# A change to a kernel

A Trainium2 kernel in raw Bass. Each change is traced through the code before it is run; then its result is given, and at the end why.

## The inputs

From the reference program:

~~~python
D_MODEL = 2048
BATCH = 1
SEQ = 256
DEPTH = 1
DEC_BATCH = 8
DEC_SEQ = 1
PAST_LEN = 2048
PAGE_SIZE = 128
F32 = jnp.float32
HEAD_DIM = 128
RET_HEADS = D_MODEL // (2 * HEAD_DIM)
NSA_HEADS = D_MODEL // (2 * HEAD_DIM)
NSA_KV_HEADS = 2
RET_W = RET_HEADS * HEAD_DIM
NSA_W = NSA_HEADS * HEAD_DIM
KV_W = NSA_KV_HEADS * HEAD_DIM
MIX_W = RET_W + NSA_W
RET_CHUNK = 128
RET_ROPE_THETA = 10000.0
ROPE_THETA = 500000.0
ROT_DIM = HEAD_DIM // 4
CMP_BLOCK = 64
SEL_TOPK = 16
WINDOW = 512
WIN_Q_BLOCK = 128
SEL_Q_BLOCK = 64
N_GROUPS = 4
EXPERTS_PER_GROUP = 8
N_EXPERTS = N_GROUPS * EXPERTS_PER_GROUP
EXPERT_TOPK = 2
D_EXPERT = 512
MOE_BLOCK = 128
LN_EPS = 1e-5
GN_EPS = 1e-5
NEG = -1e30
DEEPNORM_ALPHA = (2 * DEPTH) ** 0.25
DEEPNORM_BETA = (8 * DEPTH) ** -0.25
SPLITS = (RET_W, RET_W, RET_W, RET_W, NSA_W, KV_W, KV_W, KV_W, KV_W, KV_W, KV_W, NSA_HEADS * 3)
IN_W = sum(SPLITS)
kernel_name = 'retnet_nsa_hymba_hmoe_deepnorm_step'
~~~

The reference program's inputs, by name, type and shape:

~~~text
x_prompt: float32 [1, 256, 2048]
x_sample: float32 [8, 1, 2048]
cache_cmp_k: float32 [1, 160, 128, 2, 128]
cache_cmp_v: float32 [1, 160, 128, 2, 128]
cache_sel_k: float32 [1, 160, 128, 2, 128]
cache_sel_v: float32 [1, 160, 128, 2, 128]
cache_win_k: float32 [1, 8, 512, 2, 128]
cache_win_v: float32 [1, 8, 512, 2, 128]
state_ret: float32 [1, 8, 8, 128, 128]
page_table: int32 [8, 16]
w_in: float32 [1, 2048, 6680]
w_cmp_k: float32 [1, 64, 128]
w_cmp_v: float32 [1, 64, 128]
ret_gn_g: float32 [1, 1024]
w_o: float32 [1, 2048, 2048]
ln1_g: float32 [1, 2048]
ln1_b: float32 [1, 2048]
w_group: float32 [1, 2048, 4]
b_group: float32 [1, 4]
w_expert: float32 [1, 2048, 32]
b_expert: float32 [1, 32]
w_gate: float32 [1, 32, 2048, 512]
w_up: float32 [1, 32, 2048, 512]
w_down: float32 [1, 32, 512, 2048]
ln2_g: float32 [1, 2048]
ln2_b: float32 [1, 2048]
~~~

## The kernel

This version passes the check below. Parts that the changes do not touch are left out, as marked.

~~~python
from contextlib import ExitStack
import numpy as np
import concourse.bass as bass
from concourse import mybir
F32 = mybir.dt.float32
I32 = mybir.dt.int32
ALU = mybir.AluOpType
F32R = mybir.dt.float32r
ACT = mybir.ActivationFunctionType
AX_X = mybir.AxisListType.X
P = 128
D = 2048
KT = D // P
NP_TOK, NS_TOK = 256, 8
T = NP_TOK + NS_TOK
TOK = ((0, 128), (128, 128), (256, 8))
DH = 128
H = 8
# ... lines 19 to 24 left out
CHUNK = 512
# ... lines 26 to 31 left out
BS = 32
NOVER = 2 * T // BS
N_FIRST, WIDE_AT = 2, (9, 16)
N_WIDE = len(WIDE_AT)
NB = NE + N_WIDE
POSITION = tuple(e for e in range(NE) for _ in range(1 + (e in WIDE_AT)))
FIRST_BLOCK = tuple(POSITION.index(e) for e in range(NE))
BY_RANK = WIDE_AT + tuple(e for e in range(N_FIRST, NE) if e not in WIDE_AT) + tuple(range(N_FIRST))
# ... lines 40 to 46 stand in the diff
SCALE = DH ** -0.5
ALPHA = 2.0 ** 0.25
NEG = -1e30
EPS = 1e-5
RET_SCALE = DH ** -0.5
def _rope_table(pos, rot, theta):
# ... lines 53 to 55 left out
def _layout(parts):
    at, places = 0, {}
    for name, a in parts:
# ... lines 59 to 61 left out
    for name, a in parts:
        table[:a.shape[0], places[name][0]:places[name][0] + a.shape[1]] = a
    return table, places
def constants():
# ... lines 66 to 78 left out
    prompt = [
        ("ident", np.eye(P)), ("dmask", dmask), ("causal", causal),
# ... lines 81 to 86 left out
        ("eps", np.full((P, 1), EPS)),
# ... lines 88 to 90 left out
    router = [
        ("ident", np.eye(P)), ("eps", np.full((P, 1), EPS)),
# ... lines 93 to 109 left out
    sample = [
        ("own", eye8), ("own_add", (eye8 - 1.0) * -NEG),
# ... lines 112 to 116 left out
        ("earlier", np.tile((b33[None] < b33[:, None]).reshape(1, -1) * 1.0, (16, 1))),
# ... lines 118 to 129 left out
    def link(self, ins):
        ins.then_inc(self.sem, 1)
        self.k += 1
        self.eng.wait_ge(self.sem, self.value())
# ... lines 134 to 158 left out
SLOT = 4 * CHUNK
NSLOT = 17
# ... lines 161 to 169 left out
FRONT_SLOTS = 3
# ... lines 171 to 181 left out
def phase_f(nc, block, a, o, m, sem):
    arena, ps, ft, cst = m.arena, m.ps, m.xt, m.cst
    _, CP = constants()[0]
    c_ = lambda n, r=P: cst[0:r, CP[n][0]:CP[n][0] + CP[n][1]]
    ident = c_("ident")
    take = Taker(arena, 0, KVC)
    ring = take(FRONT_SLOTS, KT, 2 * DH)
# ... lines 189 to 209 left out
    stats, agg, rstd = take(2, 2, 6), take(2, 2, 2), take(2, 2)
# ... lines 211 to 219 left out
    S = {n: sem(n) for n in names.split()}
# ... lines 221 to 234 left out
    def _(sp):
        for pair, col in enumerate(GROUP_COLS):
# ... lines 237 to 240 left out
            if pair == 0:
                for part in range(4):
                    k4 = slice(4 * part, 4 * part + 4)
                    sp.dma_start(x[:, k4, :], a["x_t"].rearrange("p (k t) -> p k t", k=KT)[:, k4, :]).then_inc(loaded[part], 16)
                    sp.dma_start(ring[:, 0, k4, :], w_in[:, k4, col:col + 2 * DH]).then_inc(loaded[part], 16)
                continue
            for part in (0, 1):
                k8 = slice(8 * part, 8 * part + 8)
                sp.dma_start(ring[:, pair % FRONT_SLOTS, k8, :], w_in[:, k8, col:col + 2 * DH]).then_inc(w_full[pair % FRONT_SLOTS][part], 16)
# ... lines 250 to 255 left out
    def _(pool):
        pool.memset(zero, 0.0).then_inc(S["zero_ready"], 1)
        pool.memset(w_gl, 0.0).then_inc(S["zero_ready"], 1)
        for g in (0, 1):
            src = a["page_table"][4 * g:4 * g + 4, :].rearrange("s n -> (s n)").unsqueeze(1).unsqueeze(2)
            pool.dma_start(page_of[:, g:g + 1], src.broadcast_to([64, 2, 1])).then_inc(S["rows_in"], 16)
# ... lines 262 to 295 left out
        pool.tensor_copy(m.runs.rearrange("p d (h f) -> p d h f", h=H),
                         ident.rearrange("p (f d) -> p d f", d=ND).unsqueeze(2).broadcast_to([P, ND, H, P // ND])).then_inc(S["s_spread"], 1)
# ... lines 298 to 305 left out
    def _(act):
        A = nc.scalar
# ... lines 308 to 311 left out
        def tok_out(p):
            act.wait_ge(S["k_tok"], p + 1)
            A.copy(tok[:, p], ps[:, 2 + p % 2, :].rearrange("p (t c) -> p t c", t=2)).then_inc(S["tok_in"], 1)
# ... lines 315 to 318 left out
        def take_tile(n):
            act.wait_ge(S["tile_done"], n + 1)
            bank = ps[:, n % 2, 0:T]
            if n < 4:
                A.copy(kt[:, n // 2, n % 2], bank).then_inc(S["a_free"], 1)
            elif n < 6:
                A.copy(ck_t[:, n % 2], bank).then_inc(S["a_free"], 1)
            elif n < Q_TILE:
# ... lines 327 to 329 left out
                A.copy(v_t[:, n % 2], bank[:, 0:NP_TOK]).then_inc(S["a_free"], 1)
            elif n < R_TILE:
# ... lines 332 to 334 left out
                A.copy(q_t[:, i % 3], bank).then_inc(S["a_free"], 1)
            else:
                r, j = (n - R_TILE) // 8, (n - R_TILE) % 8
                h = 2 * r + j % 2
                if j in (4, 5):
# ... lines 340 to 342 left out
                    A.copy(rv_t[:, j % 2], bank[:, 0:NP_TOK]).then_inc(S["a_free"], 1)
                elif j in (6, 7):
# ... lines 345 to 347 left out
                    A.activation(rg_t[:, j % 2], bank[:, 0:NP_TOK], ACT.Silu).then_inc(S["a_free"], 1)
# ... lines 349 to 357 left out
        def retained(h):
# ... lines 359 to 361 left out
            A.activation(k_dec[:, u], ps[:, 2 + u, 256:512].rearrange("p (t d) -> p t d", t=2), ACT.Copy,
                         scale=c_("k_dec")[:, h:h + 1]).then_inc(S["r_kv"], 1)
        for n in range(N_TILES + 3):
            if n == 2:
                act.wait_ge(S["gl_in"], 16)
                act.wait_ge(S["zero_ready"], 2)
                A.copy(w_gl[:, :, 0:NGL], gl_packed.rearrange("p (k n) -> p k n", k=KT)).then_inc(S["gl_wide"], 1)
# ... lines 369 to 376 left out
            if n in (14, 20):
                out, src = (("s_wk", "win_k"), ("s_wv", "win_v"))[n // 20]
                dst = o[out].rearrange("a s t k d -> (a s) t (k d)")
                act.dma_start(dst[:, 0:WIN - 1, :], a[src][:, 1:WIN, :]).then_inc(S["win_moved"], 16)
            if n == 10:
                act.wait_ge(S["c4_ready"], 1)
                A.copy(kc4, ps[:, 4, 0:8].rearrange("p (k b) -> p k b", k=KV))
                A.copy(vc4[0:4, :], ps[0:4, 4, 256:512]).then_inc(S["c4_in"], 1)
            if n == 12:
                act.wait_ge(S["gl_done"], 1)
                A.copy(gl_sb, ps[:, 4, 0:T]).then_inc(S["gl_ev"], 1)
# ... lines 388 to 397 left out
            if Q_TILE + 3 <= n < R_TILE + 3:
                act.wait_ge(S["n_pt"], n - Q_TILE - 2)
                A.copy(prob_t[:, 0:512], ps[:, 4, :]).then_inc(S["a_pt"], 1)
# ... lines 401 to 409 left out
            if Q_TILE + 3 <= n < R_TILE + 3:
                i = n - Q_TILE - 3
                act.wait_ge(S["n_o"], i + 1)
                A.copy(ft[:, H + i, 0:NP_TOK], ps[:, 7, 0:NP_TOK]).then_inc(S["n_out"], 1)
            if n >= R_TILE + 6:
                r, j = (n - R_TILE) // 8, (n - R_TILE) % 8
                if j in (6, 7):
                    h = 2 * r + j - 6
                    act.wait_ge(S["r_var"], h + 1)
                    A.activation(rstd[:, h % 2], agg[:, h % 2, :, 1], ACT.Sqrt, bias=c_("eps")).then_inc(S["r_std"], 1)
        act.wait_ge(S["s_rows"], 1)
        A.copy(rows[0:64, 0:2, :], ps[0:64, 2, 128:384].rearrange("p (g d) -> p g d", g=2))
        A.copy(rows[0:32, 2, :], ps[0:32, 2, 384:512]).then_inc(S["s_rows_in"], 1)
        act.wait_ge(S["gate_out"], 16)
    @block.vector
    def _(v):
        done = m.dve = Counter(v, m.dve_done)
# ... lines 427 to 435 left out
        def rope_full(n):
# ... lines 437 to 441 left out
            bank = ps[:, n % 2, 0:T]
# ... lines 443 to 445 left out
            v.sem_inc(S["v_free"], 1)
            v.tensor_tensor(by_head(G_RK if is_k else G_RQ)[:, h], r_tmp[0][:, NP_TOK:T], r_tmp[1][:, NP_TOK:T], ALU.add)
            done.link(v.tensor_tensor(out[:, 0:NP_TOK], r_tmp[0][:, 0:NP_TOK], r_tmp[1][:, 0:NP_TOK], ALU.add))
            v.sem_inc(S["r_k" if is_k else "r_q"], 1)
# ... lines 450 to 462 left out
        def shares(i):
# ... lines 464 to 475 left out
            v.sem_inc(S["n_prob"], 1)
# ... lines 477 to 485 left out
        def normed(h):
            u = h % 2
            v.wait_ge(S["r_o"], h + 1)
            bank = ps[:, 4 + u]
# ... lines 490 to 500 left out
            v.tensor_scalar(o_n[:, u, 1], o1[:, u], agg[:, u, 1, 0:1], rstd[:, u, 1:2], ALU.subtract, ALU.mult).then_inc(S["r_on"], 1)
# ... lines 502 to 517 left out
        def pool_sum(u):
# ... lines 519 to 523 left out
            v.sem_inc(S["gath_free"], 1)
            if g:
                v.sem_inc(S["wsl_free"], 1)
# ... lines 527 to 589 left out
        v.sem_inc(S["pooled"], 1)
    @block.tensor
    def _(pe):
        def half(n, part):
# ... lines 594 to 599 left out
            cols = slice(n % 2 * DH, n % 2 * DH + DH)
# ... lines 601 to 725 left out
        def sample_rows():
# ... lines 727 to 730 left out
            pe.transpose(ps[0:32, 2, 3 * P:4 * P], s_t[:, G_KVW, 0:32], ident).then_inc(S["s_rows"], 1)
# ... lines 732 to 793 left out
def phase_s(nc, block, a, o, m, sem):
    arena, ps, xt, ident, tr = m.arena, m.ps, m.xt, m.cst[:, 0:P], m.s_t
# ... lines 796 to 830 left out
    S = {n: sem(n) for n in names.split()}
# ... lines 832 to 916 left out
    def _(act):
        A = nc.scalar
        def exps(h):
            act.wait_ge(S["s_nm"], h + 1)
            A.activation(prob[:, h, :], prob[:, h, :], ACT.Exp, bias=nm[:, h, 0:1], accum_out=sums[:, h, 0:1])
            A.activation(probw[:, h, :], probw[:, h, :], ACT.Exp, bias=nm[:, h, 1:2], accum_out=sums[:, h, 1:2]).then_inc(S["s_exp"], 1)
        def turned_probs(h):
            act.wait_ge(S["s_pt"], h + 1)
            A.copy(pt[:, h], ps[:, h, :].rearrange("p (j r) -> p j r", j=4)).then_inc(S["s_pt_a"], 1)
        def keep_out(q):
            act.wait_ge(S["s_vst"], 2 * q + 2)
            A.copy(outs[:, 2 * q:2 * q + 2, :], ps[:, 4 + q, :].rearrange("p (b d) -> p b d", b=2)).then_inc(S["s_out_a"], 1)
        for i in range(2 * NS_TOK):
            if i >= 2:
                act.wait_ge(S["s_scored"], i - 1)
            for c in range(5):
                n = 5 * i + c
                act.wait_ge(S["s_turned"], n + 1)
                A.copy(keys_t[:, i % 2, c], ps[:, 5 + n % 3, :]).then_inc(S["s_keys"], 1)
            if i == 1:
                act.wait_ge(S["s_kct"], 1)
                A.copy(kct.rearrange("p a b -> p (a b)"), ps[:, 3, :]).then_inc(S["s_kct_in"], 1)
            if i == 1:
                act.wait_ge(S["s_v"], 1)
                A.copy(v_row[:, 0:4].rearrange("p s e -> p (s e)"), ps[:, 4, :]).then_inc(S["s_v_in"], 1)
                A.copy(v_row[:, 4:8].rearrange("p s e -> p (s e)"), ps[:, 1, :]).then_inc(S["s_v_in"], 1)
            if i == 2:
                act.wait_ge(S["s_cmax"], 1)
                A.activation(prob_c[0:64, :], prob_c[0:64, :], ACT.Exp, bias=cn[0:64], accum_out=csum[0:64]).then_inc(S["s_cexp"], 1)
# ... lines 946 to 953 left out
        A.activation(std[0:64, :], agg[0:64, 1:2], ACT.Sqrt, bias=m.cst[0:64, CP["eps"][0]:CP["eps"][0] + 1]).then_inc(S["s_std"], 1)
        keep_out(2)
        act.wait_ge(S["s_ft"], 1)
        A.copy(xt[:, 0:H, NP_TOK:T], ps[:, 2, 256:320].rearrange("p (s h) -> p h s", h=H)).then_inc(S["s_ftin"], 1)
        act.wait_ge(S["s_ot"], 1)
        A.copy(xt[:, H:2 * H, NP_TOK:T], ps[:, 0, 0:64].rearrange("p (s h) -> p h s", h=H)).then_inc(S["s_fin"], 1)
# ... lines 960 to 962 left out
    def _(v):
        done = m.dve
        def own_columns(bank, row):
            own = s_("heads")[:, 56:64].unsqueeze(1).broadcast_to([P, 64, H])
# ... lines 967 to 997 left out
        def shares(h):
# ... lines 999 to 1034 left out
        own_add, own = s_("own_add", 64).unsqueeze(2), s_("own", 64).unsqueeze(2)
# ... lines 1036 to 1063 left out
        done.link(v.tensor_tensor(eqt[0:16], eqt[0:16], s_("earlier", 16).rearrange("p (a b) -> p a b", a=NBLK + 1), ALU.mult))
# ... lines 1065 to 1100 left out
    def _(pe):
# ... lines 1102 to 1129 left out
        def turn_peaks(h):
            pe.wait_ge(S["s_peak"], h + 1)
            pe.transpose(ps[0:2, 3, 0:P], mx[:, h, :], ident).then_inc(S["s_mxt"], 1)
        def turn_back(h):
            pe.wait_ge(S["s_top"], h + 1)
            pe.transpose(ps[:, 3, 404:406], m_row[0:2, :], ident[0:2, 0:2]).then_inc(S["s_back"], 1)
        def totals(h):
            pe.wait_ge(S["s_exp"], h + 1)
            pe.matmul(ps[:, 3, 408:410], s_("same_row"), sums[:, h, :], start=True, stop=True).then_inc(S["s_tot"], 1)
# ... lines 1139 to 1146 left out
        def values(b):
            h, u, i = b // 4, b % 4, NS_TOK + b
            cols = slice((b % 2) * 256, (b % 2) * 256 + 256)
# ... lines 1150 to 1178 left out
        for i in range(2 * NS_TOK + 1):
# ... lines 1180 to 1223 left out
            if i == 12:
                totals(0)
# ... lines 1226 to 1232 left out
        totals(1)
# ... lines 1234 to 1252 left out
def phase_m(nc, a, o, m, sem):
    arena, ps, xt = m.arena, m.ps, m.xt
    _, _, (cr, CR) = constants()
    r_ = lambda n, r=P: m.cr[0:r, CR[n][0]:CR[n][0] + CR[n][1]]
    ident = r_("ident")
    ring = view(arena, 0, NSLOT, SLOT)
    extra_slots = view(arena, LN0, N_EXTRA, SLOT)
    h = view(arena, H0, 3, D)
    ht = view(arena, LN0, KT, T)
    sums_y = view(arena, LN0, 2, D)
# ... lines 1263 to 1265 left out
    agg, rstd, shift, gb_x = lasting(3, 2), lasting(3), lasting(3), lasting(2, KT)
# ... lines 1267 to 1269 left out
    acc_s, ln_rows, same = late(CHUNK), late(2, CHUNK), late(P)
    fin, s_stat, s_mv, s_dev, s_nmean, s_rstd, same_32 = late(2, 4, 6), late(6), late(2), late(1), late(1), late(1), late(BS)
    sm, top = Taker(arena, TMP0, XT0 - 452), Taker(arena, XT0 - 452, XT0 - 68)
    stats = sm(3, KT, 6)
    gb_r, cols = sm(2, KT), sm(2, n_lg)
    spread, lg_t = top(2, n_lg), top(T)
    gb_in = sm(P)
    bias, lg = sm(n_lg), sm(3, n_lg)
# ... lines 1278 to 1283 left out
    both, sums = sm(3, NE), sm(2, NE)
# ... lines 1285 to 1293 left out
    ye = big(D)
    versus, stepped = view(ye, 0, NE, NE), view(ye, 0, len(STEPS), NE)
    ge, listed = view(ye, 0, NOVER, NE), view(ye, NOVER * NE, NE - N_FIRST, NE)
    at_block, in_block, prod = view(ye, 1536, 3, NE), view(ye, 1632, 3, NE), view(ye, 1728, 2, 3, NE)
    sel_t = m.sel_t
    names = (
# ... lines 1300 to 1306 stand in the diff
    wu = a["w_up"].rearrange("e (p k) f -> e p k f", p=P)
    wd = a["w_down"].rearrange("e (u p j) f -> e u p j f", p=P, j=2)
    n_wo = 16
    final_first = n_wo + 12 * (NE - 1)
    def slot_of(c):
# ... lines 1312 to 1332 left out
    def at_slot(s):
        return ring[:, s] if s < NSLOT else extra_slots[:, s - NSLOT]
    def over_pair(j):
        return (("gate", "up")[j // 2 % 2], j // 4 * 2 + j % 2) if j < 8 else ("down", j - 8)
    n_static = n_wo + 12 * NE
    last_use = {slot_of(c): c for c in range(n_static) if slot_of(c) < NSLOT}
# ... lines 1339 to 1348 stand in the diff
        free = (S["used"], last_use[s] + 1) if c < len(spare) else (S["o_used"], c - len(spare) + 1)
        return s, 16 * fills, free
    position = POSITION
    ends_position = [b + 1 == NB or position[b + 1] != position[b] for b in range(NB)]
    held = [b for b in range(NB) if not ends_position[b]]
    n_units = 9
# ... lines 1355 to 1368 left out
    with nc.Block() as block:
# ... lines 1370 to 1373 left out
        def _(sp):
            def one_weight(s, eid, j, landed):
# ... lines 1376 to 1378 left out
                else:
                    src = (wg if what == "gate" else wu)[eid, :, 4 * i:4 * i + 4, :]
                    sp.dma_start(at_slot(s).rearrange("p (k f) -> p k f", k=4), src).then_inc(landed, 16)
            def weight_pair(s, eid, i, landed):
# ... lines 1383 to 1385 left out
                else:
                    src = (wg, wu)[i % 2][eid, :, i // 2 * 8:i // 2 * 8 + 8, :]
                    sp.dma_start(both.rearrange("p (k f) -> p k f", k=8), src).then_inc(landed, 16)
# ... lines 1389 to 1411 left out
            for k, name in enumerate(("ln2_g", "ln2_b")):
                sp.wait_ge(S["used"], last_use[own[k]] + 1)
                sp.dma_start(ln2[k], a[name].broadcast_to([P, D])).then_inc(S["f_ln"], 16)
            n_over = extra(sp)
            def over(i):
                with sp.If(n_over > i):
# ... lines 1418 to 1425 left out
            for half in (0, 1):
                sp.wait_ge(S["f_o"], half + 1)
                cols = slice(half * D // 2, (half + 1) * D // 2)
                sp.dma_start(o["y_p"][0, 0:P, cols], sums_y[:, 0, cols]).then_inc(S["f_st"], 16)
            sp.wait_ge(S["f_so"], 1)
            for c in range(4):
                sp.dma_start(o["y_s"].rearrange("a b d -> (a b) d")[:, c * CHUNK:(c + 1) * CHUNK], acc_s[BS * c:BS * c + NS_TOK, :]
                             ).then_inc(S["f_st"], 16)
            sp.wait_ge(S["f_st"], 16 * 8)
        @block.gpsimd
        def _(pool):
# ... lines 1437 to 1441 left out
            for j, name in enumerate(("ln2_g", "ln2_b")):
                for c in range(4):
                    pool.dma_start(ln_rows[BS * c:BS * c + NS_TOK, j, :], a[name][:, c * CHUNK:(c + 1) * CHUNK].broadcast_to([NS_TOK, CHUNK])
                                   ).then_inc(S["f_lnq"], 16)
        @block.scalar
        def _(act):
            A = nc.scalar
            for part in range(4):
                act.dma_start(ht[:, 4 * part:4 * part + 4, :],
                              a["x_t"].rearrange("p (k t) -> p k t", k=KT)[:, 4 * part:4 * part + 4, :]).then_inc(S[f"c_x{part}"], 16)
                if part == 0:
# ... lines 1453 to 1457 left out
                    act.dma_start(bias, a["b_r"].broadcast_to([P, n_lg])).then_inc(S["c_in"], 16)
            for n in range(KT):
                act.wait_ge(S["c_tr"], n + 1)
                if n == KT - 1:
                    act.wait_ge(S["c_lt"], 1)
                    A.copy(lg_t[0:n_lg, :], ps[0:n_lg, 4, 0:T]).then_inc(S["c_lt_in"], 1)
                    act.wait_ge(S["c_stats"], 1)
                eight = slice(n * P // KT, (n + 1) * P // KT)
                for t in (0, 1):
                    A.copy(in_order(t, P)[:, eight, :], ps[:, 2 + n % 2, t * P:(t + 1) * P].rearrange("p (q k) -> p q k", k=KT))
                A.copy(in_order(2, NS_TOK)[:, eight, :], ps[0:NS_TOK, 2 + n % 2, 2 * P:3 * P].rearrange("p (q k) -> p q k", k=KT)).then_inc(S["c_rows_in"], 1)
            act.wait_ge(S["c_mv"], 1)
            A.activation(rstd, agg[:, :, 1], ACT.Sqrt, bias=r_("eps")).then_inc(S["c_std"], 1)
            act.wait_ge(S["c_h"], 1)
            for t, (t0, n) in enumerate(TOK):
                A.activation(h[0:n, t], h[0:n, t], ACT.Identity, bias=shift[0:n, t:t + 1], scale=rstd[0:n, t:t + 1]).then_inc(S["c_h"], 1)
# ... lines 1474 to 1478 left out
            def gathered(b):
                act.wait_ge(S["d_gath"], b + 1)
                A.copy(xg.rearrange("p k q -> p (k q)"), ps[:, 2, :]).then_inc(S["d_xg"], 1)
# ... lines 1482 to 1484 left out
            def hidden_turned(b):
                act.wait_ge(S["d_ht"], b + 1)
                A.copy(hs.rearrange("p c u s -> p (c u s)"), ps[:, 1, 0:4 * BS]).then_inc(S["d_hs"], 1)
            def gates_turned(n, first, rows):
                act.wait_ge(S["d_turn"], n + 1)
                A.copy(sel_t[first:first + rows, 0:T], ps[0:rows, 5, 0:T]).then_inc(S["d_turned"], 1)
            def outputs(b, first):
                act.wait_ge(*down_done(b))
                for n in range(4):
                    last = A.copy(ye[first:first + BS, n * CHUNK:(n + 1) * CHUNK], ps[BS * n:BS * n + BS, 4, :])
                last.then_inc(S["d_ye"], 1)
            def over(i):
                with act.If(n_over > i):
                    act.wait_ge(S["o_gath"], i + 1)
                    A.copy(xg.rearrange("p k q -> p (k q)"), ps[:, 2, :]).then_inc(S["o_xg"], 1)
                    act.wait_ge(S["o_turn"], i + 1)
                    A.copy(sel_t[64:96, 0:T], ps[0:BS, 5, 0:T]).then_inc(S["o_turned"], 1)
                    act.wait_ge(S["o_used"], 12 * i + 8)
                    A.activation(hb[64:P, :], ps[0:64, 0, 0:2 * P], ACT.Silu).then_inc(S["o_sil"], 1)
                    act.wait_ge(S["o_ht"], i + 1)
                    A.copy(hs.rearrange("p c u s -> p (c u s)"), ps[:, 1, 0:4 * BS]).then_inc(S["o_hs"], 1)
                    act.wait_ge(S["o_used"], 12 * i + 12)
                    for n in range(4):
                        last = A.copy(ye[64:96, n * CHUNK:(n + 1) * CHUNK], ps[BS * n:BS * n + BS, 4, :])
# ... lines 1509 to 1514 stand in the diff
                    n_over = extra(act)
                if b == final:
# ... lines 1517 to 1522 stand in the diff
                hidden_turned(b)
                if b % 4 == 1 and b < final:
                    gates_turned(b // 4, 0, P)
                if b == 0:
                    act.wait_ge(S["c_idx"], 1)
                if b < final - 1:
                    outputs(b, BS * (b % 4))
                elif b < final:
# ... lines 1531 to 1562 stand in the diff
                act.dma_start(o["y_p"][0, P:2 * P, cols], sums_y[:, 1, cols]).then_inc(S["f_st"], 16)
        @block.vector
        def _(v):
            done = m.dve
            done.link(v.memset(agg, 1.0))
            done.link(v.memset(sel_t[:, T:T_WIDE], 0.0))
            def affine():
# ... lines 1570 to 1575 left out
                v.tensor_reduce(cols[:, 1], w_beta.rearrange("p k n -> p n k"), AX_X, ALU.add)
                v.tensor_reduce(cols[:, 0], w_r.rearrange("p k n -> p n k"), AX_X, ALU.add).then_inc(S["c_cols"], 1)
            def spread_in():
                v.wait_ge(S["c_spread"], 1)
                v.tensor_copy(spread[:, 0], ps[:, 5, 128:128 + n_lg])
                v.tensor_tensor(spread[:, 1], ps[:, 5, 128 + n_lg:128 + 2 * n_lg], bias, ALU.add)
# ... lines 1582 to 1609 left out
            done.link(v.reciprocal(rstd, rstd))
# ... lines 1611 to 1615 left out
            v.tensor_tensor(shift, shift, rstd, ALU.mult).then_inc(S["c_h"], 1)
            for t, (_, n) in enumerate(TOK):
                last = v.scalar_tensor_tensor(lg[0:n, t], lg[0:n, t], rstd[0:n, t:t + 1], spread[0:n, 1], ALU.mult, ALU.add)
# ... lines 1619 to 1627 left out
            first_of(goh, gl, gm, r_("desc4"), NG)
# ... lines 1629 to 1637 left out
            first_of(oh[0], sel, em, r_("desc8"), EPG)
            done.link(v.scalar_tensor_tensor(sel, oh[0], -TAKEN, sel, ALU.mult, ALU.add))
            done.link(v.tensor_reduce(m2, sel, AX_X, ALU.max))
            first_of(oh[1], sel, m2, r_("desc8"), EPG)
            v.tensor_tensor(m1, m2, em, ALU.subtract).then_inc(S["c_sub"], 1)
            v.tensor_tensor(goh, goh, b3(r_("valid"), NG), ALU.mult)
# ... lines 1644 to 1680 left out
            def select(of, first, at, n, over=None):
                def link(ins, name):
                    if over is None:
                        done.link(ins)
                    else:
                        ins.then_inc(S[name], 1)
                        v.wait_ge(S[name], over + 1)
                cols = slice(at, at + n)
# ... lines 1689 to 1722 left out
            def add_outputs(n):
                for u in range(n_units):
                    v.wait_ge(S["d_comb"], n_units * n + u + 1)
                    add_unit(u).then_inc(S["d_add"], 1)
            def own_added():
                for t in (0, 1):
                    v.wait_ge(S["d_pair"], t + 1)
                    for c in range(4):
                        out = sums_y[:, t, c * CHUNK:(c + 1) * CHUNK]
                        v.tensor_tensor(out, out, ps[:, PAIR_BANK[t][c], :], ALU.add).then_inc(S["d_paired"], 1)
                v.wait_ge(S["d_pair"], 3)
                v.tensor_tensor(acc_s, acc_s, ps[:, PAIR_BANK[0][0], :], ALU.add).then_inc(S["d_paired"], 1)
            def residual(c):
                chunk = slice(c * CHUNK, (c + 1) * CHUNK)
                v.wait_ge(S["d_spread"], c + 1)
                v.wait_ge(S["used"], FIRST_EXTRA + N_EXTRA)
                for t, (_, n) in enumerate(TOK):
                    R = slice(0, n) if t < 2 else slice(BS * c, BS * c + n)
                    out = sums_y[R, t, chunk] if t < 2 else acc_s[R]
                    some = in_order(t, n)[:, c * CHUNK // KT:(c + 1) * CHUNK // KT, :]
# ... lines 1743 to 1768 left out
            done.link(v.tensor_tensor(listed[0:1], first_row(place), r_("starts", 1).unsqueeze(2).broadcast_to([1, NE - N_FIRST, NE]), ALU.is_equal))
            done.link(v.tensor_tensor(listed[0:1], listed[0:1], first_row(r_("experts")), ALU.mult))
# ... lines 1771 to 1793 left out
            done.link(v.tensor_tensor(ge[0:1], endb[0:1].unsqueeze(1).broadcast_to([1, NOVER, NE]),
                                      r_("over", 1).unsqueeze(2).broadcast_to([1, NOVER, NE]), ALU.is_le))
# ... lines 1796 to 1799 left out
            v.sem_inc(S["d_ln_free"], 1)
            done.link(v.memset(acc_s, 0.0))
            done.link(v.tensor_reduce(same_32, ident.rearrange("p (a r) -> p r a", a=4), AX_X, ALU.add))
            done.link(v.tensor_scalar(same.rearrange("p (a r) -> p a r", a=4), same_32.unsqueeze(1).broadcast_to([P, 4, BS]), 0.25, None, ALU.mult))
            def over(i):
                with v.If(n_over > i):
# ... lines 1806 to 1810 left out
                    v.tensor_tensor(xs_4, turned_rows, per_row[0], ALU.mult).then_inc(S["o_xm"], 1)
                    v.wait_ge(S["o_xm"], i + 1)
                    v.tensor_tensor(xs_4, xs_4, per_row[1], ALU.add).then_inc(S["o_xs"], 1)
                    v.wait_ge(S["o_sil"], i + 1)
                    v.tensor_tensor(hb[64:P, :], hb[64:P, :], ps[64:P, 0, 0:2 * P], ALU.mult).then_inc(S["o_hb"], 1)
# ... lines 1816 to 1821 stand in the diff
                if b == 4:
                    residual(3)
                if b == HOIST:
                    n_over = extra(v)
                if b == final:
                    v.wait_ge(S["d_ye"], final)
                    for which in (0, 1):
                        v.memset(sel_q[which][:, T:T_WIDE], 0.0)
# ... lines 1830 to 1834 left out
                if 1 <= b < 4:
                    residual(b - 1)
                if b and b + 1 < NB:
                    turned(b + 1)
                if b % 4 == 2 and b // 4 + 1 < N_GROUP:
# ... lines 1840 to 1852 stand in the diff
                v.wait_ge(S["f_rs"], t + 1)
# ... lines 1854 to 1871 stand in the diff
            done.link(v.scalar_tensor_tensor(acc_s, acc_s, s_nmean, ln_rows[:, 0, :], ALU.add, ALU.mult))
            v.scalar_tensor_tensor(acc_s, acc_s, s_rstd, ln_rows[:, 1, :], ALU.mult, ALU.add).then_inc(S["f_so"], 1)
            normed(1)
        @block.tensor
        def _(pe):
            def spare_products(count):
                for _ in range(count):
                    pe.matmul(ps[:, 7, :], ident, m.cr[:, 0:CHUNK], start=True, stop=True)
            def affine_turned():
                pe.wait_ge(S["c_in"], 112)
                pe.transpose(ps[:, 5, 0:2 * KT], gb_in[0:2 * KT, :], ident[0:2 * KT, 0:2 * KT]).then_inc(S["c_gbt"], 1)
            def spread_columns():
                pe.wait_ge(S["c_cols"], 1)
                pe.matmul(ps[:, 5, 128:128 + 2 * n_lg], r_("ones"), cols.rearrange("p j n -> p (j n)"), start=True, stop=True
                          ).then_inc(S["c_spread"], 1)
            def from_tile(n):
# ... lines 1888 to 1890 left out
                for t, (t0, rows) in enumerate(TOK):
                    last = pe.transpose(ps[0:rows, 2 + n % 2, t * P:(t + 1) * P], ht[:, n, t0:t0 + rows], ident)
# ... lines 1893 to 1898 left out
            for n in range(KT):
# ... lines 1900 to 1902 left out
                for k in range(KT):
                    last = pe.matmul(ps[:, n % 2, 0:T], ring[:, PLACE[n], k * P:(k + 1) * P], xt[:, k, :], start=(k == 0), stop=(k == KT - 1))
# ... lines 1905 to 1915 left out
            for t, (t0, n) in enumerate(TOK):
                last = pe.matmul(ps[0:n, 5, t * n_lg:(t + 1) * n_lg], lg_t[0:n_lg, t0:t0 + n], ident[0:n_lg, 0:n_lg], start=True, stop=True)
# ... lines 1918 to 1920 left out
            for t in range(3):
                pe.matmul(ps[:, 5, 32 * t:32 * t + 32], r_("before"), both[:, t], start=True, stop=(t == 0))
                if t:
                    pe.matmul(ps[:, 5, 32 * t:32 * t + 32], r_("ones"), both[:, 0] if t == 1 else sums[:, 0], start=False, stop=True)
            pe.matmul(ps[:, 6, 32:64], r_("ones"), sums[:, 1], start=True, stop=True).then_inc(S["c_cum"], 1)
# ... lines 1926 to 1932 left out
            def turn():
                for q in range(4):
                    last = pe.transpose(ps[:, 3, q * P:(q + 1) * P], xg[:, q, :], ident)
                return last
            def turn_gates(at, width):
                for t, (t0, n) in enumerate(TOK):
                    last = pe.transpose(ps[0:width, 5, t0:t0 + n], pick_w[0:n, t, at:at + width], ident[0:n, 0:n])
                return last
            def repeat_gates(at, bank):
                for t, (t0, n) in enumerate(TOK):
                    for c in range(4):
                        last = pe.matmul(ps[BS * c:BS * c + BS, bank, t0:t0 + n], pick_w[0:n, t, at:at + BS], ident[0:n, 0:n], start=True, stop=True)
                return last
            def hidden(slots, landed, release, freed, between=None):
                for i in range(4):
# ... lines 1948 to 1952 left out
                    for kk in range(4):
                        k = 4 * i + kk
                        for q in range(4):
                            w, at = at_slot(slots[first + 2 * (q // 2)]), kk * CHUNK + q % 2 * (CHUNK // 2)
# ... lines 1957 to 1985 left out
            def combine(n, n_ye, n_turned, rows):
# ... lines 1987 to 1990 left out
                for u in range(n_units):
                    if n_units * n + u >= 3:
                        pe.wait_ge(S["d_add"], n_units * n + u - 2)
# ... lines 1994 to 2002 left out
            def own_rows(bank, which, t, c, start):
                rows = slice(BS * c, BS * c + BS)
                t0, n = TOK[t]
                return pe.matmul(ps[:, bank, :], sel_q[which][rows, t0:t0 + n], yq[which][rows, :], start=start, stop=True)
            def own_samples(bank, which):
                for c in range(4):
                    rows = slice(BS * c, BS * c + BS)
                    last = pe.matmul(ps[rows, bank, :], sel_q[which][rows, 2 * P:T_WIDE], yq[which][rows, :], start=True, stop=True)
                return last
            def own_sums(i):
                if i < 3:
                    pe.wait_ge(S["d_ye"], final)
                    pe.wait_ge(S["d_turned"], N_GROUP)
                    for c in range(4):
                        if i == 2 and c == 3:
                            pe.wait_ge(S["d_paired"], 2)
                        last = own_rows(PAIR_BANK[i - 1][c], 0, i - 1, c, True)
                    last.then_inc(S["d_pair"], 1)
                else:
                    pe.wait_ge(S["d_paired"], 1)
                    own_samples(PAIR_BANK[0][0], 0).then_inc(S["d_pair"], 1)
            def over(i):
                with pe.If(n_over > i):
                    if i == 0:
                        pe.wait_ge(S["f_y"], 1)
# ... lines 2028 to 2031 left out
                    if i:
                        pe.wait_ge(S["o_turned"], i)
                        pe.wait_ge(S["o_add"], n_units * i)
# ... lines 2035 to 2045 left out
                    for u in range(n_units):
                        if n_units * i + u >= 3:
                            pe.wait_ge(S["o_add"], n_units * i + u - 2)
                        unit(u, slice(64, 96), 5 + u % 3).then_inc(S["o_comb"], 1)
                    pe.wait_ge(S["o_add"], n_units * (i + 1))
# ... lines 2051 to 2057 left out
            for b in range(NB):
# ... lines 2059 to 2061 left out
                if b == HOIST:
                    n_over = extra(pe)
                if b == final:
                    pe.wait_ge(S["d_add"], n_units * (N_GROUP - 1))
# ... lines 2066 to 2070 left out
                last = hidden(slots[0:8], [landed[0:2], [], landed[2:4], []], release, S["used"],
                              own_sums if b == final else
                              (lambda i: combine(b // 4 - 1, b, b // 4, slice(0, P)) if i == 2 else None) if b % 4 == 0 and b else None)
# ... lines 2074 to 2086 left out
                if b % 4 == 1 and b < final:
                    if b > 4:
                        pe.wait_ge(S["d_add"], n_units * (b // 4))
# ... lines 2090 to 2092 left out
                    pe.wait_ge(S["d_ye"], b)
                last = down(slots[8:12], [down_landed(position[b], f) for f in range(4)], release, S["used"])
                if not release:
                    last.then_inc(S["d_dn"], 1)
                if b < 4:
# ... lines 2098 to 2121 stand in the diff
                over(0)
                last_sums()
def trunk(nc, a, o):
    with ExitStack() as ctx:
        m = Memory()
        keep_t = ctx.enter_context(nc.sbuf_tensor("keep", [P, KEEP], F32))
        m.arena = ctx.enter_context(nc.sbuf_tensor("arena", [P, END], F32))
        m.ps = ctx.enter_context(nc.psum_tensor("ps", [P, 8, 512], F32))
# ... lines 2130 to 2153 left out
        own = []
        def take(name):
            own.append(nc.alloc_semaphore(name=name))
            return own[-1]
# ... lines 2158 to 2160 left out
        nc.clear_and_free_semaphores(own)
# ... lines 2162 to 2169 left out
def host_layout(i):
# ... lines 2171 to 2173 left out
    x = np.concatenate([i["x_prompt"].reshape(NP_TOK, D), i["x_sample"].reshape(NS_TOK, D)], 0)
# ... lines 2175 to 2204 left out
~~~

## The check

Each version is built for the chip and then run in the instruction-level simulator with its race detector on. The run must end, and the outputs must be finite and agree with the reference within bounds. A version can fail by a data race, a semaphore race, a deadlock, NaN or inf, wrong values, a read of memory that it has not written, or a refusal by the build. The simulator fills memory that was never written with NaN and refuses most reads of bytes that still belong to an earlier tile. The race detector takes semaphore waits and drains, with what follows from them, as order. Queue order serves between TensorE's matmuls and transposes, except in the row-tile case below; on another engine it does not order a compute instruction's write after an earlier compute instruction's read, whatever the distance. It also counts as data races, when nothing orders them, two engines on one PSUM bank and 32-partition quadrant, reads included; two matmuls from different row tiles of one tiling mode into one bank and quadrant; and two Pool instructions in which different Q7 cores both read or both write the same 16 partitions, the cores being counted from each operand's start partition. A wait on an engine's compute instruction covers its earlier compute instructions. Most reads of SBUF or PSUM bytes last written under another tensor's name are refused, padding included.

## Change 1, to the kernel above

~~~diff
--- before.py
+++ after.py
@@ -40,7 +40,6 @@
 STEPS = tuple((r, FIRST_BLOCK[BY_RANK[r]] - FIRST_BLOCK[BY_RANK[r - 1]] - 1) for r in range(1, NE)
               if FIRST_BLOCK[BY_RANK[r]] != FIRST_BLOCK[BY_RANK[r - 1]] + 1)
 N_GROUP = -(-NB // 4)
-SUM_BANK, SAMPLE_BANK = 4, 0
 PAIR_BANK = ((2, 5, 6, 7), (1, 3, 4, 5))
 HOIST = 6
 FAR = 65536.0
@@ -1300,7 +1299,7 @@
         "c_in c_x0 c_x1 c_x2 c_x3 c_gbt c_gw c_cols c_spread c_hp c_tr c_stats c_rows_in c_lt c_lt_in c_mv c_std c_h c_lg c_gx c_sub c_exp c_e c_cum c_order c_idx "
         "used d_ln_zero d_sel d_gath d_xg d_xt d_xm d_xs d_gu d_sil d_hb d_ht d_hs d_dn d_ye d_turn d_turned d_comb d_add d_ln d_spread d_ln_free "
         "d_pair d_paired o_code o_eq o_sel o_gath o_xg o_xt o_xm o_xs o_sil o_hb o_ht o_hs o_ye o_turn o_turned o_comb o_add o_used "
-        "f_ln f_lnq f_y f_comb f_add f_total f_less f_sq f_std f_rs f_smv f_mean f_dev f_var f_sstd f_sub f_o f_so f_st ")
+        "f_ln f_lnq f_y f_comb f_more f_total f_lin f_less f_sq f_var_t f_std f_rs f_smv f_mean f_dev f_var f_sstd f_sub f_o f_so f_st ")
     S = {n: sem(n) for n in names.split()}
     full = m.full
     wg = a["w_gate"].rearrange("e (p k) f -> e p k f", p=P)
@@ -1339,10 +1338,11 @@
     by_use = sorted(range(NSLOT), key=lambda s: last_use[s])
     own, spare = by_use[0:5], by_use[5:]
     assert all(last_use[s] < final_first for s in own)
-    ln2, squares, centred = [ring[:, s] for s in own[0:2]], ring[:, own[3]], ring[:, own[4]]
+    ln2, centred = [ring[:, s] for s in own[0:2]], [ring[:, s] for s in own[3:5]]
     ends = Taker(arena, own[2] * SLOT, (own[2] + 1) * SLOT)
     yq, sel_q = [ends(CHUNK), ends(CHUNK)], [ends(T_WIDE), ends(T_WIDE)]
-    shares, total, less, spread_of = ends(2, 8), ends(2, 4), ends(2), ends(2)
+    shares, total, less, spread_of = ends(2, 8), ends(2), ends(2), ends(2)
+    parts, less_old, y_total = ends(2, 4), ends(2), ends(1)
     def over_slot(c):
         s = spare[c % len(spare)]
         fills = (s in PLACE[0:n_wo]) + 1 + c // len(spare)
@@ -1509,6 +1509,8 @@
                     last.then_inc(S["o_ye"], 1)
                     if i + 1 < NOVER:
                         over(i + 1)
+            def old_total(t):
+                A.activation(ye, sums_y[:, t], ACT.Copy, accum_out=total[:, t:t + 1]).then_inc(S["f_total"], 1)
             gathered(0)
             for b in range(NB):
                 if b == HOIST:
@@ -1517,6 +1519,11 @@
                     act.wait_ge(S["d_turn"], N_GROUP)
                     A.copy(sel_q[0][:, 0:T], ps[:, 5, 0:T])
                     A.copy(sel_q[1][:, 0:T], ps[:, 6, 0:T]).then_inc(S["d_turned"], 1)
+                    for t in (0, 1):
+                        act.wait_ge(S["d_paired"], 4 * t + 4)
+                        if t:
+                            act.wait_ge(S["f_total"], 1)
+                        old_total(t)
                 hidden(b)
                 if b + 1 < NB:
                     gathered(b + 1)
@@ -1531,32 +1538,34 @@
                     act.wait_ge(*down_done(b))
                     A.copy(yq[0], ps[:, 4, :]).then_inc(S["d_ye"], 1)
             act.wait_ge(*down_done(final))
-            A.copy(yq[1], ps[:, 4, :]).then_inc(S["f_y"], 1)
+            A.activation(yq[1], ps[:, 4, :], ACT.Copy, accum_out=y_total).then_inc(S["f_y"], 1)
             over(0)
+            with act.If(n_over > 0):
+                act.wait_ge(S["f_more"], 1)
+                act.wait_ge(S["f_total"], 2)
+                old_total(0)
+                act.wait_ge(S["f_total"], 3)
+                old_total(1)
             A.activation(shares[:, 0, 4:5], r_("eps"), ACT.Sqrt)
-            def totals(t):
+            act.wait_ge(S["f_total"], 2)
+            def deviation(t):
                 for c in range(4):
                     chunk = slice(c * CHUNK, (c + 1) * CHUNK)
-                    act.wait_ge(S["f_add" if t == 0 else "f_comb"], c + (1 if t == 0 else 3))
-                    src = sums_y[:, 0, chunk] if t == 0 else ps[:, SUM_BANK + c, :]
-                    A.activation(squares[:, chunk] if t == 0 else sums_y[:, 1, chunk], src, ACT.Copy, accum_out=total[:, t, c:c + 1]).then_inc(S["f_total"], 1)
-                act.wait_ge(S["f_total"], 4 * t + 4)
-                A.activation(shares[:, t, 0:4], total[:, t, :], ACT.Copy, scale=-1.0 / D, accum_out=less[:, t:t + 1]).then_inc(S["f_less"], 1)
-            def deviation(t):
-                act.wait_ge(S["f_less"], t + 1)
-                A.activation(squares, sums_y[:, t], ACT.Square, bias=less[:, t:t + 1], accum_out=spread_of[:, t:t + 1]).then_inc(S["f_sq"], 1)
-                act.wait_ge(S["f_sq"], t + 1)
-                A.activation(rstd[:, t:t + 1], spread_of[:, t:t + 1], ACT.Sqrt, scale=1.0 / D, bias=r_("eps")).then_inc(S["f_std"], 1)
-            totals(0)
+                    act.wait_ge(S["f_comb"], 4 * t + c + 2)
+                    A.activation(ye[:, chunk], ps[:, 4 * t + c, :], ACT.Square, bias=less[:, t:t + 1], accum_out=parts[:, t, c:c + 1]).then_inc(S["f_sq"], 1)
+                act.wait_ge(S["f_sq"], 4 * t + 4)
+                A.activation(shares[:, t, 0:4], parts[:, t, :], ACT.Copy, scale=1.0 / D, accum_out=spread_of[:, t:t + 1]).then_inc(S["f_var_t"], 1)
+                act.wait_ge(S["f_var_t"], t + 1)
+                A.activation(rstd[:, t:t + 1], spread_of[:, t:t + 1], ACT.Sqrt, bias=r_("eps")).then_inc(S["f_std"], 1)
+            act.wait_ge(S["f_less"], 1)
             deviation(0)
             act.wait_ge(S["f_mean"], 1)
-            A.activation(s_nmean, ps[:, 1, 0:1], ACT.Copy, scale=-1.0).then_inc(S["f_dev"], 1)
+            A.activation(s_nmean, ps[:, 0, 0:1], ACT.Copy, scale=-1.0).then_inc(S["f_dev"], 1)
             act.wait_ge(S["f_dev"], 1)
             A.activation(s_dev, s_mv[:, 0:1], ACT.Square, bias=s_nmean).then_inc(S["f_dev"], 1)
-            totals(1)
+            deviation(1)
             act.wait_ge(S["f_var"], 1)
-            A.activation(s_rstd, ps[:, 1, 1:2], ACT.Sqrt, bias=r_("eps")).then_inc(S["f_sstd"], 1)
-            deviation(1)
+            A.activation(s_rstd, ps[:, 0, 1:2], ACT.Sqrt, bias=r_("eps")).then_inc(S["f_sstd"], 1)
             for half in (0, 1):
                 act.wait_ge(S["f_o"], half + 3)
                 cols = slice(half * D // 2, (half + 1) * D // 2)
@@ -1816,6 +1825,7 @@
                     for u in range(n_units):
                         v.wait_ge(S["o_comb"], n_units * i + u + 1)
                         add_unit(u).then_inc(S["o_add"], 1)
+                    v.wait_ge(S["o_add"], n_units * (i + 1))
                     if i + 1 < NOVER:
                         over(i + 1)
             for b in range(NB):
@@ -1840,13 +1850,15 @@
                     v.wait_ge(S["d_turn"], b // 4 + 1)
                     select(code, P * (b // 4 + 1), 0, P)
             over(0)
+            with v.If(n_over > 0):
+                v.sem_inc(S["f_more"], 1)
+                v.wait_ge(S["f_total"], 4)
             def less_mean(t):
-                v.wait_ge(S["f_less"], t + 1)
-                if t == 0:
-                    v.wait_ge(S["f_ln"], 32)
-                else:
-                    v.wait_ge(S["f_o"], 2)
-                v.scalar_tensor_tensor(centred, sums_y[:, t], less[:, t:t + 1], ln2[0], ALU.add, ALU.mult).then_inc(S["f_sub"], 1)
+                for c in range(4):
+                    chunk = slice(c * CHUNK, (c + 1) * CHUNK)
+                    v.wait_ge(S["f_comb"], 4 * t + c + 2)
+                    last = v.scalar_tensor_tensor(centred[t][:, chunk], ps[:, 4 * t + c, :], less[:, t:t + 1], ln2[0][:, chunk], ALU.add, ALU.mult)
+                last.then_inc(S["f_sub"], 1)
             def normed(t):
                 v.wait_ge(S["f_std"], t + 1)
                 v.reciprocal(rstd[:, t:t + 1], rstd[:, t:t + 1]).then_inc(S["f_rs"], 1)
@@ -1854,18 +1866,20 @@
                 v.wait_ge(S["f_sub"], t + 1)
                 for half in (0, 1):
                     cols = slice(half * D // 2, (half + 1) * D // 2)
-                    v.scalar_tensor_tensor(sums_y[:, t, cols], centred[:, cols], rstd[:, t:t + 1], ln2[1][:, cols], ALU.mult, ALU.add).then_inc(S["f_o"], 1)
+                    v.scalar_tensor_tensor(sums_y[:, t, cols], centred[t][:, cols], rstd[:, t:t + 1], ln2[1][:, cols], ALU.mult, ALU.add).then_inc(S["f_o"], 1)
+            v.wait_ge(S["f_total"], 2)
+            done.link(v.tensor_scalar(less_old, total, -1.0 / D, None, ALU.mult))
+            v.wait_ge(S["f_lin"], 1)
+            v.scalar_tensor_tensor(less, ps[:, 6, 0:2], -1.0 / D, less_old, ALU.mult, ALU.add).then_inc(S["f_less"], 1)
             v.wait_ge(S["f_comb"], 1)
-            for c in range(4):
-                chunk = slice(c * CHUNK, (c + 1) * CHUNK)
-                v.tensor_tensor(sums_y[:, 0, chunk], sums_y[:, 0, chunk], ps[:, c, :], ALU.add).then_inc(S["f_add"], 1)
-            v.wait_ge(S["f_comb"], 2)
-            done.link(v.tensor_tensor(acc_s, acc_s, ps[:, SAMPLE_BANK, :], ALU.add))
+            done.link(v.tensor_tensor(acc_s, acc_s, ps[:, 7, :], ALU.add))
             done.link(v.bn_stats(s_stat, acc_s))
             v.bn_aggr(s_mv, s_stat).then_inc(S["f_smv"], 1)
+            v.wait_ge(S["f_ln"], 32)
+            v.wait_ge(S["f_less"], 1)
             less_mean(0)
+            less_mean(1)
             normed(0)
-            less_mean(1)
             v.wait_ge(S["f_lnq"], 128)
             v.wait_ge(S["f_sstd"], 1)
             v.reciprocal(s_rstd, s_rstd)
@@ -2098,24 +2112,25 @@
                     spread(b)
             def last_sums():
                 pe.wait_ge(S["f_y"], 1)
-                def second_sum(c):
-                    pe.matmul(ps[:, SUM_BANK + c, :], ident, sums_y[:, 1, c * CHUNK:(c + 1) * CHUNK], start=True, stop=False)
-                for c in range(4):
-                    last = own_rows(c, 1, 0, c, True)
-                last.then_inc(S["f_comb"], 1)
-                second_sum(0)
-                pe.wait_ge(S["f_add"], 1)
-                own_samples(SAMPLE_BANK, 1).then_inc(S["f_comb"], 1)
-                for c in range(1, 4):
-                    second_sum(c)
-                for c in range(4):
-                    own_rows(SUM_BANK + c, 1, 1, c, False).then_inc(S["f_comb"], 1)
-                pe.wait_ge(S["f_add"], 2)
-                pe.wait_ge(S["f_smv"], 1)
-                pe.matmul(ps[:, 1, 0:1], same, s_mv[:, 0:1], start=True, stop=True).then_inc(S["f_mean"], 1)
+                for t in (0, 1):
+                    last = pe.matmul(ps[:, 6, t:t + 1], sel_q[1][:, t * P:(t + 1) * P], y_total, start=True, stop=True)
+                last.then_inc(S["f_lin"], 1)
+                own_samples(7, 1).then_inc(S["f_comb"], 1)
+                for t in (0, 1):
+                    for c in range(4):
+                        bank = 4 * t + c
+                        if bank == 6:
+                            pe.wait_ge(S["f_less"], 1)
+                        if bank == 7:
+                            pe.wait_ge(S["f_smv"], 1)
+                        pe.matmul(ps[:, bank, :], ident, sums_y[:, t, c * CHUNK:(c + 1) * CHUNK], start=True, stop=False)
+                        own_rows(bank, 1, t, c, False).then_inc(S["f_comb"], 1)
+                pe.wait_ge(S["f_sub"], 1)
+                pe.wait_ge(S["f_sq"], 4)
+                pe.matmul(ps[:, 0, 0:1], same, s_mv[:, 0:1], start=True, stop=True).then_inc(S["f_mean"], 1)
                 pe.wait_ge(S["f_dev"], 2)
-                pe.matmul(ps[:, 1, 1:2], same, s_mv[:, 1:2], start=True, stop=False)
-                pe.matmul(ps[:, 1, 1:2], same, s_dev, start=False, stop=True).then_inc(S["f_var"], 1)
+                pe.matmul(ps[:, 0, 1:2], same, s_mv[:, 1:2], start=True, stop=False)
+                pe.matmul(ps[:, 0, 1:2], same, s_dev, start=False, stop=True).then_inc(S["f_var"], 1)
             with pe.If(n_over < 1):
                 last_sums()
             with pe.Else():
~~~

### Trace

1. The hunks, in order.
- Constants: `SUM_BANK`, `SAMPLE_BANK` removed.
- Semaphores: `f_add` removed; `f_more`, `f_lin`, `f_var_t` added.
- Slots: `squares` removed; `centred` becomes two ring slots, `own[3]` and `own[4]`. `total` shrinks to 2 columns; `parts`, `less_old`, `y_total` are new in `ends`.
- ScalarE: new `old_total(t)` copies `sums_y[:, t]` into `ye`, sums into `total[:, t]`, increments `f_total`.
- ScalarE, final block: `old_total(0)`, `old_total(1)` behind `d_paired`.
- ScalarE tail: the `yq[1]` copy also writes `y_total`; conditional redo of the totals; `deviation(t)` reads PSUM banks `4 * t + c`; sample statistics move from bank 1 to bank 0.
- VectorE `over`: closing wait on `o_add`.
- VectorE tail: conditional `f_more`/`f_total`; `less_mean(t)` reads banks `4 * t + c`; `normed` uses `centred[t]`.
- VectorE: `less_old`, `less` from bank 6, `acc_s` from bank 7; `less_mean(0)`, `less_mean(1)`, `normed(0)`.
- TensorE `last_sums`: two columns into bank 6, samples into bank 7, row sums into banks 0 to 7, sample statistics into bank 0.

2. `f_comb` by hand. `own_samples(7, 1)` raises it to 1. Then `own_rows(bank, 1, t, c, False).then_inc(S["f_comb"], 1)` gives bank 0 the value 2, bank 3 the value 5, bank 4 the value 6, bank 7 the value 9. The readers wait for `4 * t + c + 2`: 2 for bank 0, 6 for bank 4, 9 for bank 7. The counts match, and all increments come from TensorE.

3. Can the tail wait in a cycle? TensorE needs `f_y`, then raises `f_lin`. VectorE waits `f_total` 2 and `f_lin` 1, raises `f_less`; waits `f_comb` 1, raises `f_smv`. TensorE needs these only at banks 6 and 7, after both `f_lin` and the first `f_comb`. After bank 7 TensorE waits `f_sub` 1 (`less_mean(0)`, needs `f_comb` 5) and `f_sq` 4 (`deviation(0)`, needs `f_comb` 5 and `f_less`). Then `f_mean`, ScalarE's two `f_dev`, TensorE's `f_var`. `deviation(1)` needs `f_comb` 9, already reached. `normed(0)` needs `f_std` 1 from `deviation(0)`. Every printed wait in this chain is met.

4. The earlier totals. In the final block ScalarE waits `d_paired` 4, then 8, before `hidden(b)`. `own_added` raises `d_paired` four times per `t`, after `d_pair` 1 and 2, which `own_sums` raises from inside TensorE's `hidden`. Does TensorE need ScalarE's `hidden(final)` before that? `own_sums` waits on `d_ye` `final`, `d_turned` `N_GROUP` and `d_paired`, which ScalarE's earlier instructions and VectorE supply. The call site of `own_added` and the body of `hidden` are left out.

5. `ye` as scrap in `old_total`. The two writes are separated by `act.wait_ge(S["f_total"], 1)`. Earlier readers of `ye` would be the combine units; TensorE waits `d_add` `n_units * (N_GROUP - 1)` at the final block before `own_sums`, which precedes `d_pair`, `d_paired` and so `old_total`. With `n_over > 0` the next writer is `over(0)`'s copy into `ye[64:96]`, behind `o_used`; whether that chain covers `old_total(1)` runs through `f_y` (`pe.wait_ge(S["f_y"], 1)` at `i == 0`), and a wait on `f_y` covers ScalarE's earlier instructions. That wait closes it.

6. The mean. `y_total[p]` is the row sum of `yq[1][p]`, one chunk of one slot. The matmul `sel_q[1][:, t * P:(t + 1) * P]` times `y_total` contracts over all 128 partitions, so over four chunks, giving each token the sum of the last block's contribution. Both matmuls into `ps[:, 6, t:t + 1]` are single groups: the second `start=True` clears bits, not data, so column 0 survives. `less = -(bank 6)/D + less_old` is the negative mean. `less_old` is ordered by `done.link`; `y_total` by `f_y`. The arithmetic agrees with the removed `totals`.

7. Bank reuse by TensorE. Bank 6 is rewritten after `f_less`, raised by its reader. Bank 7 is rewritten after `f_smv`, which follows the linked `acc_s` add. Bank 4 was read by the `yq[1]` copy, covered by `f_y`. Bank 0 column 0 is written after `f_sub` 1 and `f_sq` 4, covering both readers of tile 0. ScalarE reads `ps[:, 0, 0:1]` after `f_mean`; TensorE writes column 1 after `f_dev` 2. Each overwrite has its wait.

8. The two readers of each row-sum bank. ScalarE:
`act.wait_ge(S["f_comb"], 4 * t + c + 2)`
`A.activation(ye[:, chunk], ps[:, 4 * t + c, :], ACT.Square, bias=less[:, t:t + 1], ...)`
VectorE:
`v.wait_ge(S["f_comb"], 4 * t + c + 2)`
`v.scalar_tensor_tensor(centred[t][:, chunk], ps[:, 4 * t + c, :], less[:, t:t + 1], ln2[0][:, chunk], ...)`
Both read the whole bank on all 128 partitions, so all four quadrants. Is either read ordered after the other?

9. Tile 0, bank 0. ScalarE's waits before its read: `f_total` 2, `f_less` 1, `f_comb` 2. `f_less` is raised by a VectorE instruction that precedes `less_mean(0)`, so it says nothing of VectorE's bank 0 read. VectorE's waits before its read: `f_total` 2, `f_lin`, `f_comb` 1, `f_ln` 32, `f_less` 1, `f_comb` 2. None follows from `f_sq`; TensorE waits on `f_sq` only after its ninth `f_comb` increment. The first VectorE wait that follows `deviation(0)` is `f_std` in `normed(0)`, which now stands after both `less_mean` calls. No printed wait orders the two reads in either direction.

10. The other banks. Banks 1 to 3 have the same gates with `f_comb` 3, 4, 5. For tile 1, `deviation(1)` follows `f_mean`, hence `f_sub` 1, which covers only `less_mean(0)`; `less_mean(1)` raises `f_sub` 2, for which ScalarE never waits. Banks 4 to 7 are unordered too. The check counts two engines on one bank and quadrant as a data race, reads included, and the Trainium skill, "PSUM — Partial Sum Buffer", reports a collision error for a ScalarE read against a VectorE read on one bank and quadrant. The removed code read `sums_y` in SBUF for these two steps.

11. Remaining places. Operands: `less_mean` takes one tensor from PSUM and one from SBUF, which is legal; all PSUM reads are fp32. `ye[:, chunk]` in `deviation(0)` follows `act.wait_ge(S["f_total"], 2)`; with `n_over > 0` the value 2 is already passed and `f_total` 4 is reached through VectorE's wait and `f_less`. `deviation(1)` follows `f_sq` 4. `total` is read only after the conditional wait for 4. `normed(t)` overwrites `sums_y[:, t]` after `f_sub` `t + 1`, which follows TensorE's reads through `f_comb`. `ends` grows by 3 columns net inside a slot of 2048; `T_WIDE` is left out. The conditional waits sit on both engines under the same `n_over > 0`.

12. Weighing. Counts, cycle and arithmetic close in steps 2 to 7, apart from the unprinted lines named in step 4. The unordered ScalarE and VectorE reads of bank 0, then banks 1 to 7, lie on the unconditional path for any `n_over`, and no wait orders them on any schedule. The forecast is a PSUM bank conflict reported as a data race at `deviation(0)` against `less_mean(0)`.

Verdict before the run: it fails with a data race (chance of passing: 6 in 100).

### Result

The version failed with a data race.

~~~text
PsumBankConflict: PSUM bank conflict (core 0): DVE READ(ps) and the earlier Activation READ(ps) both use PSUM bank 0, partitions 0-31, and nothing orders them: the earlier instruction is Activation instruction #588 and engine DVE is only synchronized with Activation instructions through #586.
Prior Instruction I-7558 : ACT Activation wait:S[f_comb]>=2 out=[dt.float32@arena_set+49992:[[52040, 128], [1, 512]], dt.float32@arena_set+26198:[[52040, 128], [1, 1]]] in=[dt.float32@ps_set:[[4096, 128], [1, 512]], dt.float32@arena_set+26194:[[52040, 128], [1, 1]], 1, 0] func=ActivationFunctionType.Square  update:S[f_sq]++1
Current Instruction I-9318 : DVE TensorScalarPtr wait:S[f_comb]>=2 out=[dt.float32@arena_set+26624:[[52040, 128], [1, 512]]] in=[dt.float32@ps_set:[[4096, 128], [1, 512]], dt.float32@arena_set+26194:[[52040, 128], [1, 1]], dt.float32@arena_set+20480:[[52040, 128], [1, 512]]] op0=AluOpType.add reverse0=False op1=AluOpType.mult reverse1=False apply_transpose=False is_tensor_scalar_addr=False is_scalar_tensor_tensor=True is_tensor_tensor_scan=False negate_second_output=False 
~~~

## Trying a fix

Steps 8 to 10 found this fault. The earlier Activation #588 is `deviation(0)`'s Square read of bank 0. The current DVE read is `less_mean(0)`'s. Both wait for `f_comb` 2, while DVE knows Activation only through #586. Banks 1 to 7 need the same order.

~~~diff
--- before.py
+++ after.py
@@ -1857,5 +1857,5 @@
                 for c in range(4):
                     chunk = slice(c * CHUNK, (c + 1) * CHUNK)
-                    v.wait_ge(S["f_comb"], 4 * t + c + 2)
+                    v.wait_ge(S["f_sq"], 4 * t + c + 1)
                     last = v.scalar_tensor_tensor(centred[t][:, chunk], ps[:, 4 * t + c, :], less[:, t:t + 1], ln2[0][:, chunk], ALU.add, ALU.mult)
                 last.then_inc(S["f_sub"], 1)
~~~

`f_sq` reaches `4 * t + c + 1` on ScalarE's read of that very bank, which itself waited for `f_comb` `4 * t + c + 2`, so both orders hold for all eight banks. No cycle arises: `deviation(1)` needs `f_mean`, hence `f_sub` 1 and `f_sq` 4, both available before `less_mean(1)`; ScalarE needs nothing from `normed(0)` there. The remaining risk is a later fault in the tail that this message hid, or wrong values. Chance of passing: 86 in 100.

The patched version passed the check.

The run confirms that the one replaced wait removes the reported conflict and that no second fault was hidden behind it; the patched version was not run on a chip. The patch cures the fault, since each VectorE read now follows ScalarE's read of the same bank. It gives up the overlap of the two readers on a bank, and `normed(0)`, which stands after `less_mean(1)`, is now also held until `f_sq` 8.

## Why change 1 failed

The rule comes from the Trainium skill, "PSUM — Partial Sum Buffer": two engines may not use one bank and quadrant unordered, reads included. That page measured ScalarE-read against VectorE-read raising a collision error with wrong read data, so on a chip the run would be expected to end with that error when the reads overlap. Before the change, both `less_mean` and `deviation` read `sums_y` in SBUF.

The trace in hindsight. Steps 8 and 9 decided it, and both hold. Step 11 is false in "`ends` grows by 3 columns net": before, 16 + 8 + 2 + 2 = 28; after, 16 + 2 + 2 + 2 + 8 + 2 + 1 = 33, a growth of 5. Banks 1 to 7 of step 10 are not reported, but the patched wait covers all eight. Step 4 rested on the left-out `own_added` call and `hidden` body, step 11 on the left-out `T_WIDE`; the patched version keeps those lines and passes, which settles both for the simulator.

To carry over. When a change moves two engines' reads from an SBUF copy to the PSUM bank itself, check, for each bank and 32-partition quadrant that both engines read, that semaphore waits order one read after the other has completed, directly or through another engine; a shared wait on the producing matmul orders neither against the other.
